# A change to a kernel

A Trainium2 kernel in raw Bass. Each change is traced through the code before it is run; then its result is given, and at the end why.

## The inputs

From the reference program:

~~~python
D_MODEL = 1024
BATCH = 1
SEQ = 512
DEPTH = 1
HEAD_DIM = 64
NSA_HEADS = 8
NSA_KV_HEADS = 2
SWA_HEADS = 8
SWA_KV_HEADS = 2
CMP_BLOCK = 32
CMP_STRIDE = 16
CMP_HIDDEN = 256
SLC_BLOCK = 64
N_SELECT = 16
NSA_WINDOW = 512
SWA_WINDOW = 128
Q_BLOCK = 128
RMS_EPS = 1e-6
NEG = -1e30
BIG = 1e30
NSA_WIDTH = NSA_HEADS * HEAD_DIM
SWA_WIDTH = SWA_HEADS * HEAD_DIM
KV_NSA = NSA_KV_HEADS * HEAD_DIM
KV_SWA = SWA_KV_HEADS * HEAD_DIM
SPLIT_SIZES = (NSA_WIDTH, 2 * KV_NSA, 2 * KV_NSA, 2 * KV_NSA, 3 * NSA_HEADS, NSA_WIDTH,
               SWA_WIDTH, 2 * KV_SWA, SWA_WIDTH, 2 * D_MODEL)
D_IN = sum(SPLIT_SIZES)
DEPTH_2 = 2
N_MIXERS = 2
N_A = (DEPTH_2 + 1) // 2
N_B = DEPTH_2 // 2
N_META = 16
EXPAND = 2
E_CONV = EXPAND * D_MODEL
CONV_WIDTH = 3
E_MLSTM = EXPAND * D_MODEL
N_HEADS = 4
DV = E_MLSTM // N_HEADS
DK = DV // 2
QK = N_HEADS * DK
CHUNK = 64
_drawn_inputs = setup_inputs
def setup_inputs(seed=0):
    out = dict(first_inputs(seed))
    for name, value in second_inputs(seed + 1).items():
        if name != "x":
            out[name + "_2"] = value
    return out
def setup_inputs(seed=0):
    import zlib
    import numpy as np
    out = dict(_drawn_inputs(seed))
    spreads = {}
    factors = {'b_ada': 2.928, 'pe_cmp_k': 45.209, 'pe_cmp_v': 8.0, 'mlstm_head_norm_w_2': 4.69}
    for name, (base, spread) in spreads.items():
        noise = np.random.default_rng([zlib.crc32(name.encode()), seed]).standard_normal(out[name].shape)
        drawn = base * np.exp(spread * noise) if base else spread * noise
        out[name] = __import__('jax').numpy.asarray(drawn.astype(out[name].dtype))
    for name, factor in factors.items():
        out[name] = (out[name] * factor).astype(out[name].dtype)
    return out
~~~

## The kernel

This version passes the check below. Parts that the changes do not touch are left out, as marked.

~~~python
import numpy as np
import concourse.bass as bass
from concourse import mybir
from concourse.alu_op_type import AluOpType as ALU
from contextlib import ExitStack
from dataclasses import dataclass
F32 = mybir.dt.float32
F32R = mybir.dt.float32r
ACT = mybir.ActivationFunctionType
AX = mybir.AxisListType
P = 128
D = 1024
KD = D // P
T1 = 512
META = 16
T2 = META + T1
# ... lines 17 to 22 left out
CB, CS = 32, 16
NC = (T1 - CB) // CS + 1
# ... lines 25 to 27 left out
KE = 2 * D // P
CHUNK = 2048
TB1 = [(0, 0, T1)]
TB2 = [(0, 0, META + 256), (1, META + 256, 256)]
STILES = [(0, META)] + [(META + P * j, P) for j in range(T1 // P)]
N_ADA, N_GATE, ADA_PARTS = 8, 4, 4
N_PROJ, N_ATT, N_WO, N_OUT = 10, 16, 4, 4
N_CIN, N_COUT, N_MLSTM = 32, 8, 40
STAGES = dict(proj=N_PROJ, att=N_ATT, wo=N_WO, out=N_OUT,
              cin=N_CIN, cout=N_COUT, mlstm=N_MLSTM)
START = {}
for _stage in STAGES:
    START[_stage] = sum(list(STAGES.values())[:len(START)])
# ... lines 41 to 48 left out
class Norm:
    squared: object
    added: object
    total: object
    root: object
    inverse: object
    spread: object
class Own:
    def __init__(self, eng, sem):
        self.eng, self.sem, self.n, self.trip, self.per, self.entry = eng, sem, 0, 0, 0, 0
    def up(self, ins):
        ins.then_inc(self.sem, 1)
        self.n += 1
# ... lines 62 to 68 stand in the diff
        self.n, self.trip, self.per = self.entry + trips * self.per, 0, 0
def build(nc, wstream, w_ada, w_ada_gate, smalls, x_t, meta_t, out_t):
    ctx = ExitStack()
    with ctx:
        def sb(name, shape, dt=F32, stack=ctx, side="left"):
            return stack.enter_context(nc.sbuf_tensor(name, [P] + list(shape), dt, side=side))
        def psum(name, shape):
            return ctx.enter_context(nc.psum_tensor(name, [P] + list(shape), F32))
# ... lines 77 to 83 stand in the diff
        s_hi, s_lo, s_chunk = sem("chunk_hi"), sem("chunk_lo"), sem("chunk_done")
        s_small, s_x, s_const, s_out = sem("small_in"), sem("x_in"), sem("const"), sem("out_stored")
        s_ada = [sem(f"ada{i}") for i in range(N_ADA)]
        s_sum = sem("pool_sums")
        n0, n1, n2, n3, n4, hn = (norm_sems(n) for n in ("n0", "n1", "n2", "n3", "n4", "hn"))
        s_own = sem("vector_own")
        s_wg, s_ada_sum, s_ada_tot = sem("gate_weights_split"), sem("ada_summed"), sem("ada_total")
        s_xn, s_xhi, s_xlo = sem("x_normed"), sem("x_hi_done"), sem("x_lo_done")
        s_proj, s_proj_out, s_q = sem("proj_tile"), sem("proj_out"), sem("queries_out")
        s_cin, s_cin_hi, s_cin_lo = sem("cmp_in"), sem("cmp_in_hi_done"), sem("cmp_in_lo_done")
        s_cmp_th, s_hid_tok, s_hidT, s_hid = sem("cmp_tanh"), sem("hidden_tokens"), sem("hidden_turned"), sem("hidden_out")
        s_gates, s_gate_th, s_gatesT, s_gates_out = sem("gates"), sem("gates_tanh"), sem("gates_turned"), sem("gates_out")
# ... lines 96 to 102 left out
        s_og, s_og_hi, s_og_lo = sem("gated"), sem("gated_hi"), sem("gated_lo")
        s_wo, s_wo_out, s_y, s_yhi, s_ylo = sem("wo_tile"), sem("wo_out"), sem("y"), sem("y_hi_done"), sem("y_lo_done")
        s_out_tile, s_out_out, s_gate_sum, s_gate_tot = (sem(n) for n in ("out_tile", "out_out", "ada_gate_summed", "ada_gate_total"))
        s_x1, s_uhi, s_ulo = sem("x1"), sem("u_hi"), sem("u_lo")
        s_cin_tile, s_cbc_out, s_conv_in = sem("cin_tile"), sem("conv_gates_out"), sem("conv_in_out")
        s_conv_th, s_conv, s_vhi, s_vlo = sem("conv_tanh_done"), sem("conv_done"), sem("conv_hi_done"), sem("conv_lo_done")
        s_conv_mul, s_hn_out = sem("conv_mul"), sem("hn_spread_out")
# ... lines 110 to 118 left out
        lin = [psum("lin0", [2, 512]), psum("lin1", [2, 512])]
        aux = [psum(f"aux{i}", [512]) for i in range(4)]
# ... lines 121 to 123 left out
        xhi = sb("x_hi", [KD, T2], F32R)
        xlo = sb("x_lo", [KD, T2], F32R)
        res = sb("residual", [KD, T2])
        ident = sb("ident", [P])
        ones = sb("ones", [P])
        tmp = sb("tmp", [2, T2])
        sq = sb("squares", [2, T2])
        ssum = sb("square_sum", [T2])
        rstd = sb("rstd", [T2])
        rcol = sb("rstd_columns", [len(STILES)])
        mask = sb("mask", [P])
        eps = sb("eps", [1])
# ... lines 136 to 143 left out
        conv_c = small_of("conv_w").rearrange("p (k w) -> p k w", w=3)
        head_c, mb_c, c_in, bada = (small_of(n) for n in ("head_w", "mgate_b", "c", "b_ada"))
        gpre, gpost, sink_c = (small_of(n) for n in ("g_pre", "g_post", "sinks"))
# ... lines 147 to 185 left out
        cin = sb("cmp_in", [CB // 2, 2, NC], stack=stage_c)
# ... lines 187 to 190 left out
        m_a = sb1("merge_a", [KD, T1])
        m_b = res
# ... lines 193 to 203 left out
        vhi = sb("conv_hi", [KE, T2], F32R, conv)
        vlo = sb("conv_lo", [KE, T2], F32R, conv)
        cb = sb("conv_b", [T2], stack=conv)
        cc = sb("conv_c_gate", [T2], stack=conv)
        cv = sb("conv_in", [2 + T2], stack=conv)
        cy = sb("conv_y", [T2], stack=conv)
        cz = sb("conv_tanh", [T2], stack=conv)
# ... lines 211 to 288 left out
        def chunk_lands_and_splits(a, first, i=0, per=0):
            h = first % 2
            a.wait_ge(raw_full[h], i * (8 * per) + 16 * (first // 2 + 1))
            if per or first > 1:
                a.wait_ge(s_chunk, i * per + (first - 1))
            a.activation(whi[h][:], raw[h][:], ACT.Copy).then_inc(s_hi, 1)
        def group(t, half, col, stride, kts, outs, hi_of, lo_of, ks=None, before=None):
            ks = range(kts) if ks is None else ks
            n = 3 * ks[0]
            for k in ks:
                if before:
                    before(k)
                c0 = k * stride + col
                for w, x in ((whi, hi_of), (whi, lo_of), (wlo, hi_of)):
                    for o, (_, t0, cnt) in outs:
                        ins = t.matmul(o, w[half][:, c0:c0 + P], x(k, t0, cnt), start=(n == 0), stop=(n == 3 * kts - 1))
                    n += 1
            return ins
        def lin_outs(slot, tbs):
            return [(lin[slot][:, b, 0:n], (b, t0, n)) for b, t0, n in tbs]
        def x_hi(k, t0, n):
            return xhi[:, k, t0:t0 + n]
        def x_lo(k, t0, n):
            return xlo[:, k, t0:t0 + n]
        def norm_add_dve(v, nm, k, n, tiles, at=0):
            v.wait_ge(nm.squared, at * tiles + (k + 1))
            if k == 1:
                v.tensor_tensor(ssum[:, 0:n], sq[:, 0, 0:n], sq[:, 1, 0:n], ALU.add).then_inc(nm.added, 1)
            elif k > 1:
                v.wait_ge(nm.added, at * (tiles - 1) + (k - 1))
                v.tensor_tensor(ssum[:, 0:n], ssum[:, 0:n], sq[:, k % 2, 0:n], ALU.add).then_inc(nm.added, 1)
        def token_tiles(tbs):
            return [(j, s0 - (META if tbs is TB1 else 0), ln) for j, (s0, ln) in enumerate(STILES)
                    if j or tbs is TB2]
        def total_columns(t, src, tbs, bank_of, first=True, last=True):
# ... lines 324 to 332 stand in the diff
                t.wait_ge(nm.squared, k + 1)
                total_columns(t, sq[:, k % 2, 0:n], tbs, lambda j: sum_banks[j], k == 0, k == KD - 1).then_inc(nm.added, 1)
        def grown_root_act(a, nm, tbs, width):
            a.wait_ge(nm.added, KD)
            for j, _, ln in token_tiles(tbs):
                ins = a.activation(rcol[0:ln, j:j + 1], sum_banks[j][0:ln, j:j + 1], ACT.Sqrt, bias=eps[0:ln, :],
                                   scale=1.0 / width)
# ... lines 340 to 349 stand in the diff
            v.wait_ge(nm.root, at + 1)
# ... lines 351 to 372 stand in the diff
            return proj[:, tile, P * j + e * DH:P * j + (e + 1) * DH]
        CHUNK_TILE = {0: K_C, 1: K_S, 3: K_W, 8: K_B}
        PROJ_ORDER = [0, 1, 3, 5, 8]
        V_TILES = (V_S, V_W, V_B)
        SBLOCKS = [(b, max(STILES[j][0], t0), t0 + n - max(STILES[j][0], t0), j)
                   for b, t0, n in TB2 for j in range(len(STILES)) if STILES[j][0] < t0 + n]
        NST, NB = len(STILES), len(SBLOCKS)
        gbuf = [tmp[:, 1, :], sq[:, 0, :]]
        U_COL = 300
        CREDIT = 2
# ... lines 383 to 388 stand in the diff
                eng.wait_ge(s_lo, i * per + (first + 1))
            eng.wait_ge(s_const, 21)
            growing_totals_pe(eng, n0, TB1, T1)
            norm_spread_pe(eng, n0, TB1)
            for q in range(ADA_PARTS):
                eng.wait_ge(s_ada_sum, q + 1)
                for j in range(16 // ADA_PARTS * q, 16 // ADA_PARTS * (q + 1)):
                    ins = eng.matmul(aux[0][:, j:j + 1], ada_acc[:, P * j:P * j + P], ones[:, 0:1], start=True, stop=True)
            ins.then_inc(s_ada_tot, 1)
# ... lines 398 to 410 stand in the diff
            def compress(c, src, half):
                chunk_ready(START["proj"] + c)
                eng.wait_ge(s_cin_lo, src + 1)
                for k in range(8):
                    for p, (x, w) in enumerate(((cin_hi[src], whi), (cin_lo[src], whi), (cin_hi[src], wlo))):
                        ins = eng.matmul(aux[2 + src][0:2 * NC, 0:256], x[:, 8 * half + k, :, :].rearrange("p g j -> p (g j)"),
                                         w[c % 2][:, 256 * k:256 * k + 256], start=(half == 0 and k == 0 and p == 0),
                                         stop=(half == 1 and k == 7 and p == 2))
                ins.then_inc(s_chunk, 1)
            def turn_hidden(src):
                eng.wait_ge(s_hid_tok, src + 1)
                for j in range(2):
                    ins = eng.transpose(aux[2 + src][:, 64 * j:64 * j + 2 * NC], hid_tok[0:2 * NC, P * j:P * j + P],
                                        ident[0:2 * NC, 0:2 * NC])
                ins.then_inc(s_hidT, 1)
            def turn_values(s, last_chunk=False):
                eng.wait_ge(s_proj_out, (4, 6, 8)[s])
                for i in range(QT):
                    ins = eng.transpose(v_banks[s][:, P * i:P * i + P], proj[:, V_TILES[s], P * i:P * i + P], ident[:])
                    if i == 0 and last_chunk:
                        ins.then_inc(s_chunk, 1)
                ins.then_inc(s_vt, 1)
            project(0, first=True)
# ... lines 434 to 471 left out
            with eng.bass.Fori(0, NPAIR, 1, engines=[eng.engine]) as ii:
                def scores(s):
# ... lines 474 to 483 left out
                    if s == 1:
                        eng.wait_ge(s_oT_out, ii * 4 + CREDIT)
# ... lines 486 to 493 left out
                def turn_outputs(i):
                    eng.wait_ge(s_o, ii * 8 + (2 * i + 2 + CREDIT))
# ... lines 496 to 499 left out
                for s in range(2 * QT):
# ... lines 501 to 508 left out
                    else:
                        eng.wait_ge(s_tile_out, ii * 6 + (s + 1 if s < 2 else s - 3 + CREDIT))
# ... lines 511 to 514 left out
                    for j in range(i + 1):
                        eng.transpose(b[1][:, P * j:P * j + P], prob[:, 512 + P * j:512 + P * j + P], ident[:])
                    eng.transpose(b[2][0:NC, 0:P], prob[:, 1024:1024 + NC], ident[:])
                    js = (1,) if i == 0 else (0, 1)
                    for j in js:
                        ins = eng.transpose(b[2][:, P + P * j:2 * P + P * j],
                                            prob[:, 1056 + P * j:1056 + P * j + P], ident[:])
# ... lines 522 to 524 left out
                    group(eng, c % 2, g * P, 256, KD, lin_outs(g, TB1), x_hi, x_lo,
                          ks=range(KD // 2, KD)).then_inc(s_chunk if g else s_att, 1)
# ... lines 527 to 533 left out
                                       v_of(tile, j, e), start=(j == 0), stop=(j == i))
                    for j in js:
                        ins = eng.matmul(o[:, 3 * DH:4 * DH], prob_T[:, 1152 + P * j:1152 + P * j + P],
                                         v_of(V_B, i - 1 + j, e), start=(j == js[0]), stop=(j == 1))
                    ins.then_inc(s_pv, 1)
                    if e == 0 and i:
# ... lines 540 to 556 stand in the diff
            chunk_ready(START["out"])
            for j in range(2):
                eng.wait_ge(s_wo_out, 15 + j)
                w_out_tile(j, range(KD - 1), lambda k: eng.wait_ge(s_ylo, k + 1))
            for j in range(2):
                w_out_tile(j, range(KD - 1, KD), lambda k: eng.wait_ge(s_ylo, k + 1)).then_inc(s_chunk if j else s_out_tile, 1)
            for j in range(2, KD):
                if j % 2 == 0:
                    chunk_ready(START["out"] + j // 2)
                eng.wait_ge(s_out_out, j - 1)
                w_out_tile(j).then_inc(s_chunk if j % 2 else s_out_tile, 1)
            for c in range(N_GATE):
                eng.wait_ge(s_gate_sum, c + 1)
                for j in range(2):
                    ins = eng.matmul(aux[0][:, 2 * c + j:2 * c + j + 1], gate_acc[:, c, P * j:P * j + P], ones[:, 0:1],
                                     start=True, stop=True)
# ... lines 573 to 582 stand in the diff
                        if j in (2, 3, 6, 7):
# ... lines 584 to 592 stand in the diff
                    if c < 2:
                        eng.wait_ge(s_conv_in, 31 + c + CREDIT)
                    eng.wait_ge(s_cout, ii * 4 + (c - 1 + CREDIT))
                    group(eng, c % 2, 0, P, KE, lin_outs(c % 2, TB2), lambda k, t0, n: vhi[:, k, t0:t0 + n],
                          lambda k, t0, n: vlo[:, k, t0:t0 + n],
                          before=(lambda k: eng.wait_ge(s_vlo, k + 1) if k >= KE - 2 else None) if c == 0 else None
                          ).then_inc(s_chunk, 1)
            eng.wait_ge(s_wm, 1)
            m = 0
            for k in range(KD):
                eng.wait_ge(s_mlo, max(k - 4, 0) + 5)
                for w, x in ((wm_hi, xhi), (wm_hi, xlo), (wm_lo, xhi)):
                    for b, t0, n in TB2:
# ... lines 606 to 608 left out
            eng.wait_ge(n3.added, KD + CREDIT)
            total_columns(eng, ssum, TB2, lambda j: aux[2]).then_inc(n3.total, 1)
            norm_spread_pe(eng, n3, TB2)
            with eng.bass.Fori(0, LH, 1, engines=[eng.engine]) as ii:
                def projections(chunks, after_first=None):
                    for c in chunks:
                        chunk_ready(START["mlstm"] + c, ii, 10)
                        for g in range(2):
# ... lines 617 to 619 left out
                            else:
                                eng.wait_ge(s_mlo_out, ii * 8 + (j - 1 + CREDIT))
                            group(eng, c % 2, g * P, 256, KD, lin_outs(g, TB2), x_hi, x_lo).then_inc(s_chunk if g else s_ml, 1)
# ... lines 623 to 640 left out
                for q, (b, t0, n, j) in enumerate(SBLOCKS):
                    s0, ln = STILES[j]
# ... lines 643 to 661 left out
                for x in range(5):
                    for b, t0, n in TB2:
# ... lines 664 to 669 left out
                        for j in js:
                            s0, ln = STILES[j]
# ... lines 672 to 701 left out
        def _(eng):
# ... lines 703 to 738 left out
            with eng.bass.Fori(0, NPAIR, 1, engines=[eng.engine]) as ii:
# ... lines 740 to 748 left out
                for s in range(2 * QT):
# ... lines 750 to 757 left out
                    act(probs_T[e][:, 0:keys], att_banks(e)[0][:, 0:keys], ACT.Copy).then_inc(s_pt_act, 1)
                    if s + 1 < 2 * QT:
                        exps(s + 1)
                    if g == 1:
                        eng.wait_ge(s_chunk, ii * 4 + (START["att"] + c + 1))
# ... lines 763 to 765 left out
                    if c == 0:
                        act(tmp[:, g, 0:T1], src, ACT.Tanh, scale=0.5).then_inc(s_z_th, 1)
                    elif c == 3:
                        eng.wait_ge(s_scored, ii * 8 + 8)
                        act(proj[:, Q_HEADS + g, :], src, ACT.Copy, scale=DH ** -0.5).then_inc(s_tile_out, 1)
                    else:
                        dst = m_a[:, bass.ds(ii * 2 + g, 1), :] if c == 1 else m_b[:, bass.ds(ii * 2 + g, 1), META:T2]
                        act(dst.rearrange("p a n -> p (a n)"), src, ACT.Tanh, scale=0.5).then_inc(s_tile_out, 1)
# ... lines 774 to 776 left out
            for k in range(KD):
                eng.wait_ge(s_og, k + 1)
                act(xhi[:, k, 0:T1], tmp[:, k % 2, 0:T1], ACT.Copy).then_inc(s_og_hi, 1)
            for c in range(N_WO):
                chunk_lands_and_splits(eng, START["wo"] + c + 1)
                for m in range(2):
                    k = 2 * c + m
                    eng.wait_ge(s_y, k + 1)
                    act(yhi[:, k, :], tmp[:, 1, 0:T1], ACT.Copy).then_inc(s_yhi, 1)
            eng.dma_start(res[:, :, META:T2], x_t).then_inc(s_x, 16)
            for c in range(N_OUT):
                chunk_lands_and_splits(eng, START["out"] + c + 1)
# ... lines 789 to 791 left out
                for g in range(2):
                    j = 2 * c + g
                    if g == 0:
                        eng.wait_ge(s_out_tile, c + 1)
                    else:
                        eng.wait_ge(s_chunk, START["out"] + c + 1)
                    if j >= 2:
                        eng.wait_ge(n1.added, max(j - 2, 1))
# ... lines 800 to 832 stand in the diff
                    eng.wait_ge(s_cout, ii * 4 + (c + 1 + CREDIT))
                    r = bass.ds(ii * 4 + c, 1)
                    eng.wait_ge(n3.added, ii * 4 + (c - 1 + CREDIT))
                    act(sq[:, c % 2, :], res[:, r, :].rearrange("p a n -> p (a n)"), ACT.Square).then_inc(n3.squared, 1)
                    act(xhi[:, r, :].rearrange("p a n -> p (a n)"), res[:, r, :].rearrange("p a n -> p (a n)"),
                        ACT.Copy, scale=norm_c[:, 1, r]).then_inc(s_mhi, 1)
            norm_root_act(eng, n3, TB2, D)
# ... lines 840 to 842 left out
            act(row[2], row[2], ACT.Exp, scale=-1.0).then_inc(s_rows_act, 1)
            eng.wait_ge(s_rows_act, 2)
            act(row[2], row[2], ACT.Ln, bias=1.0).then_inc(s_rows_act, 1)
            with eng.bass.Fori(0, LH, 1, engines=[eng.engine]) as ii:
                def output_gate_tanh(c):
                    for g in range(2):
                        k = 2 * (c - 4) + g
                        eng.wait_ge(s_ml_out, ii * 16 + (9 + k))
                        act(oz[:, k, :], oz[:, k, :], ACT.Tanh, scale=0.5).then_inc(s_o_th, 1)
                def gate_tanh(k):
                    eng.wait_ge(s_ml_out, ii * 16 + (13 + k))
                    act(sq[:, 1, :], tmp[:, 0, :], ACT.Tanh, scale=0.5).then_inc(s_z_ml, 1)
                for c in range(8):
                    chunk_lands_and_splits(eng, START["mlstm"] + c + 1, ii, 10)
                    if c == 3:
                        for q, (b, t0, n, j) in enumerate(SBLOCKS):
                            ln = STILES[j][1]
                            eng.wait_ge(s_st_out, ii * NB + (q + 1))
                            act(att_hi[0:ln, j, t0:t0 + n], att[0:ln, j, t0:t0 + n], ACT.Copy).then_inc(s_att_hi, 1)
                    if c in (4, 5):
                        output_gate_tanh(c)
                    if c == 4:
                        for j, (s0, ln) in enumerate(STILES):
                            eng.wait_ge(s_vtr, ii * NST + (j + 1))
                            act(v_hi[0:ln, j, :], aux[j % 4][0:ln, :], ACT.Copy).then_inc(s_vhi2, 1)
# ... lines 868 to 913 left out
        def _(eng):
            own = Own(eng, s_own)
            tt, ts, stt, copy = eng.tensor_tensor, eng.tensor_scalar, eng.scalar_tensor_tensor, eng.tensor_copy
            def move(out, src):
                return ts(out, src, 1.0, None, ALU.mult)
            def flat(ap):
                return ap.rearrange("p a n -> p (a n)")
# ... lines 921 to 927 left out
            for half in range(2):
                ks = slice(half * KD // 2, (half + 1) * KD // 2)
# ... lines 930 to 976 left out
            def copy_out(c, between=None):
                at = PROJ_ORDER.index(c)
# ... lines 979 to 1037 left out
            with eng.bass.Fori(0, NPAIR, 1, engines=[eng.engine]) as ii:
# ... lines 1039 to 1068 left out
                for s in range(2 * QT):
# ... lines 1070 to 1079 left out
                    tt(coef[:, 0:3], coef[:, 0:3], gcur[:, e, i, :], ALU.mult).then_inc(s_recip, 1)
# ... lines 1081 to 1087 left out
                    ts(o_b, o[:, 3 * DH:4 * DH], coef[:, 3:4], None, ALU.mult).then_inc(s_opart, 1)
                    eng.wait_ge(s_opart, ii * 16 + (2 * s + 1))
                    stt(o_a, o[:, DH:2 * DH], coef[:, 1:2], o_a, ALU.mult, ALU.add).then_inc(s_opart, 1)
                    eng.wait_ge(s_opart, ii * 16 + (2 * s + 2))
                    stt(o_a, o[:, 2 * DH:3 * DH], coef[:, 2:3], o_a, ALU.mult, ALU.add).then_inc(s_o, 1)
                    c, g = divmod(s, 2)
                    if c == 0:
                        eng.wait_ge(s_z_th, ii * 2 + (g + 1))
                        stt(flat(zz[:, g, bass.ds(ii, 1), :]), tmp[:, g, 0:T1], 1.0, lin[g][:, 0, :],
                            ALU.add, ALU.mult).then_inc(s_z_out, 1)
# ... lines 1098 to 1100 left out
            eng.wait_ge(s_tile_out, 6 * NPAIR + CREDIT)
            eng.wait_ge(s_oT_out, 4 * NPAIR + CREDIT)
            def low_og(k):
                eng.wait_ge(s_og_hi, k + 1)
                tt(xlo[:, k, 0:T1], tmp[:, k % 2, 0:T1], xhi[:, k, 0:T1].bitcast(F32), ALU.subtract).then_inc(s_og_lo, 1)
            for k in range(KD):
                x, pr = divmod(k, NPAIR)
                if k >= 2:
                    eng.wait_ge(s_og_lo, k - 1)
                stt(tmp[:, k % 2, 0:T1], zz[:, x, pr, :], 0.5, proj[:, Q_B * x + pr, :], ALU.mult, ALU.mult).then_inc(s_og, 1)
                if k:
                    low_og(k - 1)
            low_og(KD - 1)
# ... lines 1114 to 1128 stand in the diff
                tt(tmp[:, 1, 0:T1], tmp[:, 0, 0:T1], sq[:, 0, 0:T1], ALU.add).then_inc(s_y, 1)
                eng.wait_ge(s_yhi, k + 1)
                tt(ylo[:, k, :], tmp[:, 1, 0:T1], yhi[:, k, :].bitcast(F32), ALU.subtract).then_inc(s_ylo, 1)
            for c in range(N_GATE):
                eng.wait_ge(s_ada[c], 32)
                lane_sums(gate_w[:, c % 2, :], gate_acc[:, c, :], s_gate_sum)
                for k in (2 * c, 2 * c + 1):
                    norm_add_dve(eng, n1, k, T1, KD)
            eng.wait_ge(s_gate_tot, 1)
            own.up(tt(mod[:, 16:24], aux[0][:, 0:8], bada[:, 16:24], ALU.add))
# ... lines 1139 to 1196 stand in the diff
            with eng.bass.Fori(0, 2, 1, engines=[eng.engine]) as ii:
                for c in range(4):
                    eng.wait_ge(s_chunk, ii * 4 + (START["cout"] + c + 1))
                    r = bass.ds(ii * 4 + c, 1)
                    for b, t0, n in TB2:
                        ins = tt(flat(res[:, r, t0:t0 + n]), flat(res[:, r, t0:t0 + n]), lin[c % 2][:, b, 0:n], ALU.add)
                    ins.then_inc(s_cout, 1)
                    eng.wait_ge(s_mhi, ii * 4 + (c + 1))
                    eng.wait_ge(s_cout, ii * 4 + (c + 1 + CREDIT))
                    stt(flat(xlo[:, r, :]), flat(res[:, r, :]), norm_c[:, 1, r], flat(xhi[:, r, :]).bitcast(F32),
                        ALU.mult, ALU.subtract).then_inc(s_mlo, 1)
                    eng.wait_ge(n3.squared, ii * 4 + (c + 1))
                    eng.wait_ge(n3.added, ii * 4 + (c + CREDIT))
                    tt(ssum[:], ssum[:], sq[:, c % 2, :], ALU.add).then_inc(n3.added, 1)
            norm_invert_dve(eng, n3, TB2)
# ... lines 1212 to 1214 left out
            eng.wait_ge(n3.spread, 1)
            for b, t0, n in TB2:
                own.up(copy(u_rstd[:, t0:t0 + n], aux[2 + b][:, 0:n]))
            own.settle()
            for b, t0, n in TB2:
                for x, r0 in ((0, 0), (1, 32)):
                    own.up(tt(row[x][:, t0:t0 + n], u_rstd[r0:r0 + LH, t0:t0 + n], aux[b][r0:r0 + LH, 0:n], ALU.mult))
            own.settle()
            own.up(ts(row[0], row[0], mb_c[0:LH, 0:1], None, ALU.add))
            ts(row[1], row[1], mb_c[0:LH, 1:2], None, ALU.add).then_inc(s_rows_f, 1)
# ... lines 1225 to 1237 left out
            ts(row[5], row[3], -1.0, None, ALU.mult).then_inc(s_rows, 1)
            eng.wait_ge(s_rows, 1)
            eng.sem_inc(s_hn_out, 1)
            with eng.bass.Fori(0, LH, 1, engines=[eng.engine]) as ii:
                own.enter(ii, 16)
                hd = bass.ds(ii, 1)
                ts(head_row[0:LH, :], ones[0:LH, :], ident[0:LH, hd], None, ALU.mult).then_inc(s_head_row, 1)
                own.up(ts(hcur[:], head_c[:, bass.ds(ii * 4, 4)], 0.25, None, ALU.mult))
                def copy_out_ml(j):
                    if j % 2:
                        eng.wait_ge(s_chunk, ii * 10 + (START["mlstm"] + j // 2 + 1))
                    else:
                        eng.wait_ge(s_ml, ii * 8 + (j // 2 + 1))
                    dst = qk[:, j, :] if j < 4 else v_T[:, j - 4, :] if j < 8 else oz[:, j - 8, :] if j < 12 else tmp[:, 0, :]
# ... lines 1252 to 1259 left out
                s0, ln = STILES[0]
# ... lines 1261 to 1269 left out
                for q, (b, t0, n, j) in enumerate(SBLOCKS):
                    ln = STILES[j][1]
# ... lines 1272 to 1275 left out
                for q, (b, t0, n, j) in enumerate(SBLOCKS):
                    ln = STILES[j][1]
# ... lines 1278 to 1358 left out
def lay_out(i):
# ... lines 1360 to 1370 left out
    q_a, kv3, g_n, z_a, q_b, kv_b, z_b, m_a, m_b = np.split(win, [512, 1280, 1304, 1816, 2328, 2584, 3096, 4120], axis=1)
# ... lines 1372 to 1385 left out
    wo = [chunks(pairs(i[n][0], 0), 256) for n in ('w_o_nsa', 'w_o_swa')]
# ... lines 1387 to 1403 left out
    def tiles(w):
# ... lines 1405 to 1432 left out
~~~

## The check

Each version is built for the chip and then run in the instruction-level simulator with its race detector on. The run must end, and the outputs must be finite and agree with the reference within bounds. A version can fail by a data race, a semaphore race, a deadlock, NaN or inf, wrong values, a read of memory that it has not written, or a refusal by the build. The simulator fills memory that was never written with NaN and refuses most reads of bytes that still belong to an earlier tile.

## Change 1, to the kernel above

~~~diff
--- before.py
+++ after.py
@@ -62,7 +62,8 @@
         return ins
     def settle(self):
         self.eng.wait_ge(self.sem, self.trip * self.per + self.n)
-    def enter(self, trip, per):
+    def enter(self, trip, per, first=0):
+        self.n -= first * per
         self.trip, self.per, self.entry = trip, per, self.n
     def leave(self, trips):
         assert self.n - self.entry == self.per, (self.n - self.entry, self.per)
@@ -77,7 +78,7 @@
         def sem(name):
             return ctx.enter_context(nc.semaphore(name))
         def norm_sems(name):
-            total = sem(f"{name}_total") if name not in ("n0", "n2") else None
+            total = sem(f"{name}_total") if name != "n0" else None
             return Norm(sem(f"{name}_squared"), sem(f"{name}_added"), total,
                         *(sem(f"{name}_{what}") for what in ("root", "inverse", "spread")))
         raw_full = [sem("raw_full0"), sem("raw_full1")]
@@ -324,9 +325,9 @@
             for j, t0, ln in token_tiles(tbs):
                 ins = t.matmul(bank_of(j)[0:ln, j:j + 1], src[:, t0:t0 + ln], ones[:, 0:1], start=first, stop=last)
             return ins
-        def norm_total_pe(t, nm, tbs, tiles, at=0):
+        def norm_total_pe(t, nm, tbs, tiles, at=0, bank=aux[2]):
             t.wait_ge(nm.added, at * (tiles - 1) + (tiles - 1))
-            total_columns(t, ssum, tbs, lambda j: aux[2]).then_inc(nm.total, 1)
+            total_columns(t, ssum, tbs, lambda j: bank).then_inc(nm.total, 1)
         sum_banks = aux + [lin[0][:, 1, :]]
         def growing_totals_pe(t, nm, tbs, n):
             for k in range(KD):
@@ -340,10 +341,10 @@
             ins.then_inc(nm.root, 1)
         def column_parts(tbs):
             return [(P, 1, len(STILES))] + ([(META, 0, 1)] if tbs is TB2 else [])
-        def norm_root_act(a, nm, tbs, width, at=0):
+        def norm_root_act(a, nm, tbs, width, at=0, bank=aux[2]):
             a.wait_ge(nm.total, at + 1)
             for rows_, c0, c1 in column_parts(tbs):
-                ins = a.activation(rcol[0:rows_, c0:c1], aux[2][0:rows_, c0:c1], ACT.Sqrt, bias=eps[0:rows_, :],
+                ins = a.activation(rcol[0:rows_, c0:c1], bank[0:rows_, c0:c1], ACT.Sqrt, bias=eps[0:rows_, :],
                                    scale=1.0 / width)
             ins.then_inc(nm.root, 1)
         def norm_invert_dve(v, nm, tbs, at=0):
@@ -351,22 +352,24 @@
             for rows_, c0, c1 in column_parts(tbs):
                 ins = v.reciprocal(rcol[0:rows_, c0:c1], rcol[0:rows_, c0:c1])
             ins.then_inc(nm.inverse, 1)
-        def norm_spread_pe(t, nm, tbs, at=0):
+        def norm_spread_pe(t, nm, tbs, at=0, bank=2):
             t.wait_ge(nm.inverse, at + 1)
             for j, t0, ln in token_tiles(tbs):
                 b = max(b for b, first, _ in tbs if first <= t0)
                 o = t0 - tbs[b][1]
-                ins = t.matmul(aux[2 + b][:, o:o + ln], rcol[0:ln, j:j + 1].to_broadcast([ln, P]), ident[0:ln, 0:ln],
+                ins = t.matmul(aux[bank + b][:, o:o + ln], rcol[0:ln, j:j + 1].to_broadcast([ln, P]), ident[0:ln, 0:ln],
                                start=True, stop=True)
             ins.then_inc(nm.spread, 1)
-        def norm_rstd_dve(v, own, nm, tbs):
+        def norm_rstd_dve(v, own, nm, tbs, bank=2):
             v.wait_ge(nm.spread, 1)
             for b, t0, n in tbs:
-                own.up(v.tensor_copy(rstd[:, t0:t0 + n], aux[2 + b][:, 0:n]))
+                own.up(v.tensor_copy(rstd[:, t0:t0 + n], aux[bank + b][:, 0:n]))
             own.settle()
         v_banks = [lin[0][:, 1, :], lin[1][:, 1, :], aux[0]]
         def att_banks(e):
             return (aux[0], aux[1], aux[2]) if e == 0 else (aux[3], lin[0][:, 1, :], lin[1][:, 1, :])
+        def wo_bank(k, x):
+            return aux[x] if k == 1 else lin[x][:, 0, :]
         def turn_bank(i):
             return aux[1] if i < QT - 1 else lin[0][:, 1, :]
         def v_of(tile, j, e):
@@ -383,6 +386,12 @@
         def h_banks(x):
             return aux[2:4] if x % 2 == 0 else aux[0:2]
         PAIR = [(e * DH, e * DH + DH) for e in range(2)]
+        meta_sq = sq[:, 1, 0:KD * META].rearrange("p (k n) -> p k n", k=KD)
+        def cin_outs(c, g):
+            if c == 1:
+                return [(aux[2 * g + b][:, 0:n], (b, t0, n)) for b, t0, n in TB2]
+            return lin_outs(g, TB2)
+        n2_total = lin[0][:, 1, 300:300 + len(STILES)]
         @block.tensor
         def _(eng):
             def chunk_ready(first, i=0, per=0):
@@ -398,13 +407,20 @@
             def project(c, first=False, between=None):
                 at = PROJ_ORDER.index(c)
                 chunk_ready(START["proj"] + c)
+                if first:
+                    for k in range(KD):
+                        eng.wait_ge(s_xlo, k + 1)
+                        for g in range(2):
+                            ins = group(eng, c % 2, g * P, 256, KD, lin_outs(g, TB1), x_hi, x_lo, ks=[k])
+                            if k == KD - 1:
+                                ins.then_inc(s_chunk if g else s_proj, 1)
+                    return
                 for g in range(2):
                     if c == 8:
                         eng.wait_ge(s_q, g + 1)
-                    elif not first:
+                    else:
                         eng.wait_ge(s_proj_out, 2 * (at - 1) + g + 1)
-                    ins = group(eng, c % 2, g * P, 256, KD, lin_outs(g, TB1), x_hi, x_lo,
-                                before=(lambda k: eng.wait_ge(s_xlo, k + 1)) if first and g == 0 else None)
+                    ins = group(eng, c % 2, g * P, 256, KD, lin_outs(g, TB1), x_hi, x_lo)
                     ins.then_inc(s_chunk if g else s_proj, 1)
                     if g == 0 and between:
                         between()
@@ -540,17 +556,27 @@
                         turn_outputs(i - 1)
                 turn_outputs(QT - 1)
             eng.wait_ge(s_tile_out, 6 * NPAIR + CREDIT)
-            for c in range(N_WO):
+            def wo_tile(c, m, x, ks=None):
+                return group(eng, c % 2, x * 1024 + m * P, 256, 4, [(wo_bank(2 * c + m, x)[:], TB1[0])],
+                             lambda k, t0, n: x_hi(4 * x + k, t0, n), lambda k, t0, n: x_lo(4 * x + k, t0, n), ks)
+            chunk_ready(START["wo"])
+            for x in range(2):
+                for k in range(4):
+                    eng.wait_ge(s_og_lo, 4 * x + k + 1)
+                    for m in range(2):
+                        ins = wo_tile(0, m, x, ks=[k])
+                        if k == 3:
+                            ins.then_inc(s_chunk if m and x else s_wo, 1)
+            for c in range(1, N_WO):
                 chunk_ready(START["wo"] + c)
                 for m in range(2):
                     for x in range(2):
                         j = 4 * c + 2 * m + x
-                        if j >= 2:
+                        if c > 1 or m:
                             eng.wait_ge(s_wo_out, j - 1)
-                        ins = group(eng, c % 2, x * 1024 + m * P, 256, 4, lin_outs(x, TB1),
-                                    lambda k, t0, n, x=x: x_hi(4 * x + k, t0, n), lambda k, t0, n, x=x: x_lo(4 * x + k, t0, n),
-                                    before=(lambda k, x=x: eng.wait_ge(s_og_lo, 4 * x + k + 1)) if j < 2 else None)
-                        ins.then_inc(s_chunk if m and x else s_wo, 1)
+                        else:
+                            eng.wait_ge(s_wo_out, x + 1)
+                        wo_tile(c, m, x).then_inc(s_chunk if m and x else s_wo, 1)
             def w_out_tile(j, ks=None, before=None):
                 return group(eng, (j // 2) % 2, (j % 2) * P, 256, KD, lin_outs(j % 2, TB1),
                              lambda k, t0, n: yhi[:, k, t0:t0 + n], lambda k, t0, n: ylo[:, k, t0:t0 + n], ks, before)
@@ -573,10 +599,30 @@
             ins.then_inc(s_gate_tot, 1)
             norm_total_pe(eng, n1, TB1, KD)
             norm_spread_pe(eng, n1, TB1)
-            growing_totals_pe(eng, n2, TB2, T2)
-            norm_spread_pe(eng, n2, TB2)
-            with eng.bass.Fori(0, 8, 1, engines=[eng.engine]) as ii:
-                for c in range(4):
+            def cin_tile(c, g, ks=None, before=None):
+                return group(eng, c % 2, g * P, 256, KD, cin_outs(c, g), x_hi, x_lo, ks, before)
+            def second_norm(k):
+                if k == 4:
+                    norm_total_pe(eng, n2, TB2, KD, bank=n2_total)
+            LAG = 3
+            chunk_ready(START["cin"])
+            for k in range(KD + LAG):
+                if k < KD:
+                    eng.wait_ge(s_ulo, k + 1)
+                    for g in range(2):
+                        ins = cin_tile(0, g, ks=[k])
+                        if k == KD - 1:
+                            ins.then_inc(s_chunk if g else s_cin_tile, 1)
+                if k == LAG:
+                    chunk_ready(START["cin"] + 1)
+                if k >= LAG:
+                    ins = cin_tile(1, 0, ks=[k - LAG])
+            ins.then_inc(s_cin_tile, 1)
+            cin_tile(1, 1, before=second_norm).then_inc(s_chunk, 1)
+            eng.wait_ge(s_conv_in, 1 + CREDIT)
+            norm_spread_pe(eng, n2, TB2, bank=0)
+            def cin_trip(ii, cs):
+                for c in cs:
                     chunk_ready(START["cin"] + c, ii, 4)
                     for g in range(2):
                         j = 2 * c + g
@@ -584,9 +630,16 @@
                             eng.wait_ge(s_cbc_out, ii * 4 + {2: 1, 3: 2, 6: 3, 7: 4}[j])
                         else:
                             eng.wait_ge(s_conv_in, ii * 4 + ({0: -1, 1: 0, 4: 1, 5: 2}[j] + CREDIT))
-                        ins = group(eng, c % 2, g * P, 256, KD, lin_outs(g, TB2), x_hi, x_lo,
-                                    before=(lambda k: eng.wait_ge(s_ulo, k + 1)) if j == 0 else None)
+                        ins = group(eng, c % 2, g * P, 256, KD, lin_outs(g, TB2), x_hi, x_lo)
                         ins.then_inc(s_chunk if g else s_cin_tile, 1)
+            for g in range(2):
+                if g == 0:
+                    chunk_ready(START["cin"] + 2)
+                eng.wait_ge(s_cbc_out, g + 1)
+                cin_tile(2, g).then_inc(s_chunk if g else s_cin_tile, 1)
+            cin_trip(0, range(3, 4))
+            with eng.bass.Fori(1, 8, 1, engines=[eng.engine]) as ii:
+                cin_trip(ii, range(4))
             with eng.bass.Fori(0, 2, 1, engines=[eng.engine]) as ii:
                 for c in range(4):
                     chunk_ready(START["cout"] + c, ii, 4)
@@ -800,33 +853,44 @@
                     act(sq[:, g, 0:T1], lin[g][:, 0, 0:T1], ACT.Square, scale=0.5).then_inc(n1.squared, 1)
                     act(m_a[:, j, :], lin[g][:, 0, 0:T1], ACT.Copy, scale=0.5).then_inc(s_out_out, 1)
             norm_root_act(eng, n1, TB1, D)
+            chunk_lands_and_splits(eng, START["cin"] + 1)
             for k in range(KD):
                 eng.wait_ge(s_x1, k + 1)
                 act(xhi[:, k, :], res[:, k, :], ACT.Copy, scale=norm_c[:, 0, k:k + 1]).then_inc(s_uhi, 1)
-                if k >= 2:
-                    eng.wait_ge(n2.added, k - 1)
-                act(sq[:, k % 2, :], res[:, k, :], ACT.Square).then_inc(n2.squared, 1)
-            grown_root_act(eng, n2, TB2, D)
-            with eng.bass.Fori(0, 8, 1, engines=[eng.engine]) as ii:
+                act(m_a[:, k, :], res[:, k, META:T2], ACT.Square).then_inc(n2.squared, 1)
+            act(meta_sq, res[:, :, 0:META], ACT.Square).then_inc(n2.squared, 1)
+            def gates_out(ii, c):
+                u = c // 2
+                for g, dst in ((0, cb), (1, cc)):
+                    if g == 1:
+                        eng.wait_ge(s_chunk, ii * 4 + (START["cin"] + c + 1))
+                    else:
+                        eng.wait_ge(s_cin_tile, ii * 4 + (c + 1))
+                    eng.wait_ge(s_conv, ii * 2 + (u + CREDIT))
+                    for b, t0, n in TB2:
+                        ins = act(dst[:, t0:t0 + n], lin[g][:, b, 0:n], ACT.Copy)
+                    ins.then_inc(s_cbc_out, 1)
+            def conv_out(ii, u):
+                eng.wait_ge(s_conv_in, ii * 4 + (2 * u + 2 + CREDIT))
+                act(sq[:, 0, :], cz[:], ACT.Tanh, scale=0.5).then_inc(s_conv_th, 1)
+                eng.wait_ge(s_conv, ii * 2 + (u + 1 + CREDIT))
+                act(vhi[:, bass.ds(ii * 2 + u, 1), :].rearrange("p a n -> p (a n)"), tmp[:, u, :],
+                    ACT.Copy).then_inc(s_vhi, 1)
+            gates_out(0, 0)
+            chunk_lands_and_splits(eng, START["cin"] + 2)
+            norm_root_act(eng, n2, TB2, D, bank=n2_total)
+            conv_out(0, 0)
+            chunk_lands_and_splits(eng, START["cin"] + 3)
+            gates_out(0, 2)
+            chunk_lands_and_splits(eng, START["cin"] + 4)
+            conv_out(0, 1)
+            with eng.bass.Fori(1, 8, 1, engines=[eng.engine]) as ii:
                 for c in range(4):
-                    u = c // 2
                     chunk_lands_and_splits(eng, START["cin"] + c + 1, ii, 4)
                     if c % 2 == 0:
-                        for g, dst in ((0, cb), (1, cc)):
-                            if g == 1:
-                                eng.wait_ge(s_chunk, ii * 4 + (START["cin"] + c + 1))
-                            else:
-                                eng.wait_ge(s_cin_tile, ii * 4 + (c + 1))
-                            eng.wait_ge(s_conv, ii * 2 + (u + CREDIT))
-                            for b, t0, n in TB2:
-                                ins = act(dst[:, t0:t0 + n], lin[g][:, b, 0:n], ACT.Copy)
-                            ins.then_inc(s_cbc_out, 1)
+                        gates_out(ii, c)
                     else:
-                        eng.wait_ge(s_conv_in, ii * 4 + (2 * u + 2 + CREDIT))
-                        act(sq[:, 0, :], cz[:], ACT.Tanh, scale=0.5).then_inc(s_conv_th, 1)
-                        eng.wait_ge(s_conv, ii * 2 + (u + 1 + CREDIT))
-                        act(vhi[:, bass.ds(ii * 2 + u, 1), :].rearrange("p a n -> p (a n)"), tmp[:, u, :],
-                            ACT.Copy).then_inc(s_vhi, 1)
+                        conv_out(ii, c // 2)
             with eng.bass.Fori(0, 2, 1, engines=[eng.engine]) as ii:
                 for c in range(4):
                     chunk_lands_and_splits(eng, START["cout"] + c + 1, ii, 4)
@@ -1114,15 +1178,15 @@
             eng.wait_ge(s_og_lo, KD)
             for k in range(KD):
                 c, m = divmod(k, 2)
-                eng.wait_ge(s_wo, 3 * c + 2 * m + 1)
+                eng.wait_ge(s_wo, 3 * c + (2 * m + 1 if c else m + 1))
                 if k:
                     eng.wait_ge(s_y, k)
-                stt(tmp[:, 0, 0:T1], m_a[:, k, :], 1.0, lin[0][:, 0, :], ALU.add, ALU.mult).then_inc(s_wo_out, 1)
+                stt(tmp[:, 0, 0:T1], m_a[:, k, :], 1.0, wo_bank(k, 0)[:], ALU.add, ALU.mult).then_inc(s_wo_out, 1)
                 if m:
                     eng.wait_ge(s_chunk, START["wo"] + c + 1)
                 else:
-                    eng.wait_ge(s_wo, 3 * c + 2)
-                stt(sq[:, 0, 0:T1], m_b[:, k, META:T2], 1.0, lin[1][:, 0, :], ALU.add, ALU.mult).then_inc(s_wo_out, 1)
+                    eng.wait_ge(s_wo, 3 * c + (2 if c else 3))
+                stt(sq[:, 0, 0:T1], m_b[:, k, META:T2], 1.0, wo_bank(k, 1)[:], ALU.add, ALU.mult).then_inc(s_wo_out, 1)
                 eng.wait_ge(s_wo_out, 2 * k + 2)
                 if k:
                     eng.wait_ge(s_ylo, k)
@@ -1139,58 +1203,76 @@
             own.settle()
             own.up(tt(gpost[:], gpost[:], mod[:, 16:24], ALU.mult))
             norm_invert_dve(eng, n1, TB1)
-            norm_rstd_dve(eng, own, n1, TB1)
+            eng.wait_ge(n1.spread, 1)
             eng.wait_ge(s_x, 48)
             def low_u(k):
                 eng.wait_ge(s_uhi, k + 1)
                 stt(xlo[:, k, :], res[:, k, :], norm_c[:, 0, k:k + 1], xhi[:, k, :].bitcast(F32),
                     ALU.mult, ALU.subtract).then_inc(s_ulo, 1)
             for k in range(KD):
-                if k >= 2:
-                    eng.wait_ge(s_x1, k - 1)
-                own.up(stt(tmp[:, k % 2, 0:T1], m_a[:, k, :], gpost[:, k:k + 1], rstd[:, 0:T1], ALU.mult, ALU.mult))
+                if k:
+                    eng.wait_ge(s_x1, k)
+                own.up(stt(aux[3][:], m_a[:, k, :], gpost[:, k:k + 1], aux[2][:], ALU.mult, ALU.mult))
                 own.settle()
-                tt(res[:, k, META:T2], res[:, k, META:T2], tmp[:, k % 2, 0:T1], ALU.add).then_inc(s_x1, 1)
+                tt(res[:, k, META:T2], res[:, k, META:T2], aux[3][:], ALU.add).then_inc(s_x1, 1)
                 if k:
                     low_u(k - 1)
             low_u(KD - 1)
+            eng.wait_ge(n2.squared, 2)
+            own.up(tt(ssum[:, META:T2], m_a[:, 0, :], m_a[:, 1, :], ALU.add))
+            for k in range(2, KD):
+                eng.wait_ge(n2.squared, k + 1)
+                own.settle()
+                own.up(tt(ssum[:, META:T2], ssum[:, META:T2], m_a[:, k, :], ALU.add))
+            own.settle()
+            eng.wait_ge(n2.squared, KD + 1)
+            eng.tensor_reduce(ssum[:, 0:META], meta_sq.rearrange("p k n -> p n k"), AX.X, ALU.add).then_inc(n2.added, KD - 1)
+            def conv_in(ii, u, bank):
+                eng.wait_ge(s_cbc_out, ii * 4 + (2 * u + 2))
+                eng.wait_ge(s_cin_tile, ii * 4 + (2 * u + 2))
+                for b, t0, n in TB2:
+                    ins = tt(cv[:, 2 + t0:2 + t0 + n], cc[:, t0:t0 + n], bank[b][:, 0:n], ALU.mult)
+                ins.then_inc(s_conv_in, 1)
+            def conv_rest(ii, u, bank):
+                f = bass.ds(ii * 2 + u, 1)
+                eng.wait_ge(s_conv_in, ii * 4 + (2 * u + 1 + CREDIT))
+                own.up(tt(cv[:, 2:2 + T2], cv[:, 2:2 + T2], ssum[:], ALU.mult))
+                own.settle()
+                own.up(ts(cy[:], cv[:, 0:T2], flat(conv_c[:, f, 0:1]), None, ALU.mult))
+                for w in (1, 2):
+                    own.settle()
+                    own.up(stt(cy[:], cv[:, w:w + T2], flat(conv_c[:, f, w:w + 1]), cy[:], ALU.mult, ALU.add))
+                own.settle()
+                own.up(tt(cy[:], cy[:], cb[:], ALU.mult))
+                own.settle()
+                own.up(tt(cy[:], cy[:], rstd[:], ALU.mult))
+                eng.wait_ge(s_chunk, ii * 4 + (START["cin"] + 2 * u + 2))
+                for b, t0, n in TB2:
+                    ins = tt(cz[:, t0:t0 + n], rstd[:, t0:t0 + n], bank[b][:, 0:n], ALU.mult)
+                ins.then_inc(s_conv_in, 1)
+                eng.wait_ge(s_conv_th, ii * 2 + (u + 1))
+                stt(cz[:], sq[:, 0, :], 1.0, cz[:], ALU.add, ALU.mult).then_inc(s_conv_mul, 1)
+                eng.wait_ge(s_conv_mul, ii * 2 + (u + 1))
+                stt(tmp[:, u, :], cy[:], 0.5, cz[:], ALU.mult, ALU.mult).then_inc(s_conv, 1)
+                eng.wait_ge(s_vhi, ii * 2 + (u + 1))
+                tt(flat(vlo[:, f, :]), tmp[:, u, :], flat(vhi[:, f, :]).bitcast(F32), ALU.subtract).then_inc(s_vlo, 1)
+            conv_in(0, 0, aux[0:2])
             norm_invert_dve(eng, n2, TB2)
-            norm_rstd_dve(eng, own, n2, TB2)
+            norm_rstd_dve(eng, own, n2, TB2, bank=0)
             own.up(tt(ssum[:], rstd[:], rstd[:], ALU.mult))
             own.up(eng.memset(cv[:, 0:2], 0.0))
+            own.settle()
+            conv_rest(0, 0, aux[2:4])
             own.up(copy(wm_hi[:], wm[:]))
             own.settle()
             tt(wm_lo[:], wm[:], wm_hi[:].bitcast(F32), ALU.subtract).then_inc(s_wm, 1)
-            with eng.bass.Fori(0, 8, 1, engines=[eng.engine]) as ii:
-                own.enter(ii, 12)
+            conv_in(0, 1, [lin[0][:, b, :] for b in range(2)])
+            conv_rest(0, 1, [lin[1][:, b, :] for b in range(2)])
+            with eng.bass.Fori(1, 8, 1, engines=[eng.engine]) as ii:
+                own.enter(ii, 12, 1)
                 for u in range(2):
-                    f = bass.ds(ii * 2 + u, 1)
-                    eng.wait_ge(s_cbc_out, ii * 4 + (2 * u + 2))
-                    eng.wait_ge(s_cin_tile, ii * 4 + (2 * u + 2))
-                    for b, t0, n in TB2:
-                        ins = tt(cv[:, 2 + t0:2 + t0 + n], cc[:, t0:t0 + n], lin[0][:, b, 0:n], ALU.mult)
-                    ins.then_inc(s_conv_in, 1)
-                    eng.wait_ge(s_conv_in, ii * 4 + (2 * u + 1 + CREDIT))
-                    own.up(tt(cv[:, 2:2 + T2], cv[:, 2:2 + T2], ssum[:], ALU.mult))
-                    own.settle()
-                    own.up(ts(cy[:], cv[:, 0:T2], flat(conv_c[:, f, 0:1]), None, ALU.mult))
-                    for w in (1, 2):
-                        own.settle()
-                        own.up(stt(cy[:], cv[:, w:w + T2], flat(conv_c[:, f, w:w + 1]), cy[:], ALU.mult, ALU.add))
-                    own.settle()
-                    own.up(tt(cy[:], cy[:], cb[:], ALU.mult))
-                    own.settle()
-                    own.up(tt(cy[:], cy[:], rstd[:], ALU.mult))
-                    eng.wait_ge(s_chunk, ii * 4 + (START["cin"] + 2 * u + 2))
-                    for b, t0, n in TB2:
-                        ins = tt(cz[:, t0:t0 + n], rstd[:, t0:t0 + n], lin[1][:, b, 0:n], ALU.mult)
-                    ins.then_inc(s_conv_in, 1)
-                    eng.wait_ge(s_conv_th, ii * 2 + (u + 1))
-                    stt(cz[:], sq[:, 0, :], 1.0, cz[:], ALU.add, ALU.mult).then_inc(s_conv_mul, 1)
-                    eng.wait_ge(s_conv_mul, ii * 2 + (u + 1))
-                    stt(tmp[:, u, :], cy[:], 0.5, cz[:], ALU.mult, ALU.mult).then_inc(s_conv, 1)
-                    eng.wait_ge(s_vhi, ii * 2 + (u + 1))
-                    tt(flat(vlo[:, f, :]), tmp[:, u, :], flat(vhi[:, f, :]).bitcast(F32), ALU.subtract).then_inc(s_vlo, 1)
+                    conv_in(ii, u, [lin[0][:, b, :] for b in range(2)])
+                    conv_rest(ii, u, [lin[1][:, b, :] for b in range(2)])
                 own.leave(8)
             own.up(eng.memset(ssum[:], 0.0))
             eng.sem_inc(n3.added, CREDIT)
~~~

### Trace

1. Inventory, in diff order.
 - `Own.enter` gains `first`, which lowers `n` by `first * per`.
 - `norm_sems` now gives n2 a total semaphore.
 - The norm helpers gain `bank`; `wo_bank` puts tile k=1 in aux[0]/aux[1].
 - New: `meta_sq` (sq[:,1,0:128]), `cin_outs` (chunk 1 in aux[0..3]), `n2_total` (lin[0] bank 1, columns 300 to 304).
 - PE: `project(first)` goes k-major; wo chunk 0 is interleaved; cin trip 0 is peeled, with the n2 total inside it.
 - ACT: squares go into m_a and meta_sq; trip 0 is peeled; the root reads n2_total.
 - DVE: wo waits and banks change; aux[3] becomes scratch; the n2 sum runs in ssum; `conv_in`/`conv_rest` are peeled.

2. Own counts. `conv_rest` raises own 6 times (cv, cy, two taps, cb, rstd), so 12 per trip. With N counted before the loop, `enter(ii, 12, 1)` makes n = N-12, and a settle in trip 1 waits 12 + (N-12) + ups, which is right. `leave(8)` gives N-12+96 = N+84, seven trips. The assertion compares with the lowered entry, 12 = 12. Closed.

3. First projection. Groups g=0 and g=1 alternate in lin[0] bank 0 and lin[1] bank 0. `n = 3 * ks[0]` starts each group only at k=0 and stops it at k=7. The banks differ, so a start in one does not clear the other's written bits. Waits on `s_xlo` remain for every k. Closed.

4. wo chunk 0. The order at k=3 is (x0,m0), (x0,m1), (x1,m0), (x1,m1): s_wo 1, 2, 3, then s_chunk. DVE k=0 waits 1 and then 3; k=1 waits `m + 1` = 2 and then s_chunk. For c=1 the values 4, 5, 6 agree with `3 * c + 2 * m + 1` and `3 * c + 2`. Are the banks free? Chunk 1 m=0 waits `x + 1`, the k=0 readers of lin[x]; m=1 waits 5+x, the k=2 readers; c=2 m=0 waits 7+x, the k=3 readers. For aux[0]/aux[1], DVE waits for `s_oT_out` at its end value before any og, and PE waits on `s_og_lo`, so the attention readers are done. Closed.

5. x1 with PSUM scratch. `stt(aux[3][:], m_a, gpost, aux[2])` has one PSUM tensor input and an fp32 PSUM output; the following `tt` reads only aux[3] from PSUM. The Trainium skill's PSUM page allows one PSUM tensor input and 4-byte writes. `eng.wait_ge(s_x1, k)` protects aux[3], and settle protects its read. PE first writes aux[2]/aux[3] in `cin_tile(1, 1)`, after s_ulo 8, which follows s_uhi 8 and therefore s_x1 8. Meanwhile `cin_tile(1, 0)` writes only aux[0] and aux[1], last read in the mod add before any s_ulo. Closed.

6. Squares. ACT overwrites m_a[:,k] after s_x1 k+1, which follows the settled read of that slice. DVE waits squared 2, then k+1, then 9 for meta_sq, and each sum settles. The reduce raises added by 7, exactly the `tiles - 1` that PE awaits. meta_sq reads res[:,:,0:16], loaded before `s_x` 48. The [p,n,k] view reduces its last axis to 16 columns. Whether conv buffers such as cb overlay m_a is decided in left-out lines.

7. Peeled semaphores. s_cin_tile: chunk 0 g0 gives 1, chunk 1 g0 gives 2. `gates_out(0, 0)` waits 1 and chunk cin+1, raising s_cbc_out to 2; `conv_in(0, 0)` waits 2 and 2, reads aux[0:2], and raises s_conv_in to 1+CREDIT; PE then spreads n2 into those banks. `conv_rest(0, 0)` reads aux[2:4] after chunk cin+2. Chunk 2 waits s_cbc_out 1 and 2; chunk 3 waits 3 and 4. Trip 1 j=0 waits 4-1+CREDIT, three increments from trip 0; j=1 waits four. ACT splits cin+1, +2, +3, +4, and the loop resumes at cin+5. Closed.

8. Deadlock? The ACT root waits n2.total, PE needs added 7, DVE needs squared 9, and ACT issues all squares earlier. PE's wait on s_conv_in needs the gates, which need only chunk 0. No cycle.

9. n2_total's bank. `n2_total = lin[0][:, 1, 300:...]` shares lin[0] bank 1 with chunk 0 g=0, columns 0 to 255. Chunk 0's group has stopped, so cleared bits do no harm to the sum. Who reads that bank then? `gates_out(0, 0)`: `act(dst[:, t0:t0 + n], lin[g][:, b, 0:n], ACT.Copy)` with g=0, b=1. Is this read ordered with PE's total columns? PE waits only `nm.added` 7 before them. That comes from the DVE reduce, which waits squared 9; ACT raises that before `gates_out` starts. PE's other waits up to there (s_ulo 8, chunk cin+1) are also met by ACT work before the copy. The first PE wait depending on the copy is s_conv_in 1+CREDIT, after all of `cin_tile(1, 1)`. So the PE write and ACT read in one bank, on the same partitions, have no order.

10. How close are they? The copy may start once s_cin_tile is 1. PE then issues chunk 0 g=1 at k=7 (6 matmuls), chunk 1 g=0 at k=4..7 (24), and four k-steps of g=1 (24) before the totals. A prompt ACT finishes two short copies in that span, so an overlap in time is not certain. The order rests on speed alone, though, and the Trainium skill's PSUM page says engines on one bank and quadrant collide whatever the columns and must be guarded by bank.

11. The ACT root's later read of that bank: PE writes lin[0] next in chunk 2, after the n2 spread, which waits inverse and so the root. Closed.

12. Weighing: counts, banks and waits elsewhere close. The n2 total against ACT's gate copy in lin[0] bank 1 stands open on the printed lines. Disjoint columns and a long timing margin could let it through a byte-level or time-level check. The forecast leans to a reported PSUM bank conflict, with considerable doubt.

Verdict before the run: it fails with a data race (chance of passing: 48 in 100).

### Result

The version failed with a data race.

~~~text
PsumBankConflict: PSUM bank conflict (core 0): PE WRITE(lin0) and the earlier Activation READ(lin0) both use PSUM bank 1, partitions 0-31, and nothing orders them: the earlier instruction is Activation instruction #314 and engine PE is only synchronized with Activation instructions through #312.
Prior Instruction I-4613 : ACT Activation out=[dt.float32@conv_b_set+272:[[528, 128], [1, 256]]] in=[dt.float32@lin0_set+512:[[1024, 128], [1, 256]], 0, 1, 0] func=ActivationFunctionType.Copy  update:S[conv_gates_out]++1
Current Instruction I-1767 :  PE Matmult wait:S[n2_added]>=7 out=[dt.float32@lin0_set+812:[[1024, 16], [1, 1]]] in=[dt.float32@ones_set:[[128, 128], [1, 1]], dt.float32@square_sum_set:[[528, 128], [1, 16]]] start_tensor_calc=True stop_tensor_calc=True tile_size=(128, 32) tile_position=(0, 0) 
~~~

## Trying a fix

Step 9 found this fault. The PE write is the `n2` total at `lin0_set+812`, which waits only `n2_added>=7`; Activation #314 is the b=1 copy into `conv_b`, while PE knows Activation through #312. The total needs an order after `s_cbc_out` 1, which this copy raises.

~~~diff
--- before.py
+++ after.py
@@ -604,4 +604,5 @@
             def second_norm(k):
                 if k == 4:
+                    eng.wait_ge(s_cbc_out, 1)
                     norm_total_pe(eng, n2, TB2, KD, bank=n2_total)
             LAG = 3
~~~

The g=0 copies are the only readers of `lin[0]` before the total, and the second one carries increment 1 of `s_cbc_out`; the g=1 copies read `lin[1]`. Those copies need chunk 0 and the `s_conv` credit, nothing from chunk 1, so no cycle forms. The increment to 2 follows the counted one on the same engine. The remaining risk is a later conflict in the peeled trips or an overlay in left-out lines, which weighs less than the closed fault. Chance of passing: 82 in 100.

The patched version passed the check.

The pass confirms that the wait orders the total after the copy, with no cycle and no second fault in that run; the patched version was not run on a chip. The wait cures the fault and gives up only the freedom of PE to issue the total and the rest of `cin_tile(1, 1)` before that copy ends. "the only readers of `lin[0]` before the total" holds for chunk 0's tile alone: the out tiles were read there earlier. "nothing from chunk 1" holds for its matmuls alone: ACT issues `chunk_lands_and_splits(eng, START["cin"] + 1)` before the copies, so they also come after that chunk's load, which PE has already waited for through `chunk_ready`. Where `s_conv` gets its credit stands in left-out lines.

## Why change 1 failed

The rule is the one that the Trainium skill's PSUM page gives: guard PSUM by bank and quadrant, not by address. Before the change the n2 totals and the spread were issued ahead of chunk 0's tile, so no copy of that tile could meet them. On a chip, by that page, a TensorE write and a ScalarE read in one bank and quadrant at once raise `PSUM_COLLISION`, with wrong data; whether the two overlap there is not known.

The trace in hindsight. Step 9 decided it: it named the pair, the bank and the absent wait on the copy. The result settles the doubt in step 12: the check counts by bank and partitions, and needs no overlap in time. The counts recomputed (12 own ups, added 7, squared 9) hold. Step 10's 6, 24 and 24 matmuls hold too: three products for each of the two blocks of TB2 make 6 per k-step. Step 5 is loose on one point: the mod add reads only aux[0], and on the printed lines aux[1] is last read earlier, by the k=1 tile of wo; its conclusion stands. Step 6 left an overlay of cb on m_a to left-out lines; the patched version's pass reports no fault there.

To carry over. When a small result is moved into spare columns of a PSUM bank, list every other engine that may still read or write that bank in the same 32-partition quadrants, and find a wait that covers its last access; disjoint columns order nothing.
